# A change to a kernel

A Trainium2 kernel in Tile for eight cores. Each change is traced through the code before it is run; then its result is given, and at the end why.

## The inputs

From the reference program:

~~~python
D_MODEL = 1024
BATCH = 1
SEQ = 1024
DEPTH = 2
N_A_LAYERS = DEPTH // 2
N_B_LAYERS = DEPTH - N_A_LAYERS
HEAD_DIM = 64
MIX_WIDTH = D_MODEL
MEM_HEADS = 4
MEM_WIDTH = MEM_HEADS * HEAD_DIM
N_MEM = 256
LRU_WIDTH = MIX_WIDTH - MEM_WIDTH
LRU_BLOCKS = 6
LRU_BLOCK = LRU_WIDTH // LRU_BLOCKS
CONV_WIDTH = 4
LRU_C = 8.0
SWA_Q_HEADS = (MIX_WIDTH - MEM_WIDTH) // HEAD_DIM
SWA_KV_HEADS = 4
SWA_GROUP = SWA_Q_HEADS // SWA_KV_HEADS
KV_WIDTH = SWA_KV_HEADS * HEAD_DIM
WINDOW = 128
BLOCK = 128
ROPE_DIM = HEAD_DIM // 4
ROPE_THETA = 500000.0
D_FF = -(-8 * D_MODEL // (3 * 256)) * 256
A_IN_WIDTH = 2 * LRU_WIDTH + MEM_WIDTH
B_IN_WIDTH = SWA_Q_HEADS * HEAD_DIM + MEM_WIDTH
EPS = 1e-6
NEG_INF = -1e30
kernel_name = "hybrid_rglru_swa_sink_yoco"
_drawn_inputs = setup_float32
def setup_float32(seed: int = 0) -> dict:
    key = jax.random.key(0)
    ks = jax.random.split(key, 24)
    def nrm(k, shape, scale):
        return jax.random.normal(k, shape, dtype=jnp.float32) * scale
    def gain(k, shape):
        return 1.0 + 0.05 * jax.random.normal(k, shape, dtype=jnp.float32)
    u = jax.random.uniform(ks[14], (N_A_LAYERS, LRU_WIDTH), dtype=jnp.float32,
                           minval=0.81, maxval=0.998)
    a0 = jnp.sqrt(u)
    lru_lambda = jnp.log(a0) - jnp.log1p(-a0)
    return {
        "x": nrm(ks[0], (BATCH, SEQ, D_MODEL), 1.0),
        "mem": nrm(ks[1], (BATCH, N_MEM, D_MODEL), 1.0),
        "norm_mix_pre": gain(ks[2], (DEPTH, D_MODEL)),
        "norm_mix_post": gain(ks[3], (DEPTH, D_MODEL)),
        "norm_ffn_pre": gain(ks[4], (DEPTH, D_MODEL)),
        "norm_ffn_post": gain(ks[5], (DEPTH, D_MODEL)),
        "mem_norm": gain(ks[6], (D_MODEL,)),
        "w_mem_kv": nrm(ks[7], (DEPTH, D_MODEL, 2 * MEM_WIDTH), D_MODEL ** -0.5),
        "w_in_a": nrm(ks[8], (N_A_LAYERS, D_MODEL, A_IN_WIDTH), D_MODEL ** -0.5),
        "conv_w": nrm(ks[9], (N_A_LAYERS, CONV_WIDTH, LRU_WIDTH), CONV_WIDTH ** -0.5),
        "conv_b": nrm(ks[10], (N_A_LAYERS, LRU_WIDTH), 0.02),
        "w_gate_r": nrm(ks[11], (N_A_LAYERS, LRU_BLOCKS, LRU_BLOCK, LRU_BLOCK), LRU_BLOCK ** -0.5),
        "b_gate_r": nrm(ks[12], (N_A_LAYERS, LRU_WIDTH), 0.02),
        "w_gate_i": nrm(ks[13], (N_A_LAYERS, LRU_BLOCKS, LRU_BLOCK, LRU_BLOCK), LRU_BLOCK ** -0.5),
        "b_gate_i": nrm(ks[15], (N_A_LAYERS, LRU_WIDTH), 0.02),
        "lru_lambda": lru_lambda,
        "norm_kv": gain(ks[16], (D_MODEL,)),
        "w_kv_shared": nrm(ks[17], (D_MODEL, 2 * KV_WIDTH), D_MODEL ** -0.5),
        "w_in_b": nrm(ks[18], (N_B_LAYERS, D_MODEL, B_IN_WIDTH), D_MODEL ** -0.5),
        "sinks": nrm(ks[19], (N_B_LAYERS, SWA_Q_HEADS), 1.0),
        "w_out": nrm(ks[20], (DEPTH, MIX_WIDTH, D_MODEL), MIX_WIDTH ** -0.5),
        "w_ffn_in": nrm(ks[21], (DEPTH, D_MODEL, 2 * D_FF), D_MODEL ** -0.5),
        "w_ffn_out": nrm(ks[22], (DEPTH, D_FF, D_MODEL), D_FF ** -0.5),
    }
def setup_float32(seed=0):
    import zlib
    import numpy as np
    out = dict(_drawn_inputs(seed))
    spreads = {}
    factors = {'mem_norm': 2.816, 'b_gate_r': 8.0, 'b_gate_i': 7.689, 'sinks': 18.023, 'norm_kv': 7.444}
    for name, (base, spread) in spreads.items():
        noise = np.random.default_rng([zlib.crc32(name.encode()), seed]).standard_normal(out[name].shape)
        drawn = base * np.exp(spread * noise) if base else spread * noise
        out[name] = __import__('jax').numpy.asarray(drawn.astype(out[name].dtype))
    for name, factor in factors.items():
        out[name] = (out[name] * factor).astype(out[name].dtype)
    return out
def setup_inputs():
    return {k: jnp.asarray(v).astype(jnp.bfloat16) for k, v in setup_float32(0).items()}
~~~

## The kernel

This version passes the check below. Parts that the changes do not touch are left out, as marked.

~~~python
from contextlib import ExitStack
import numpy as np
import ml_dtypes
from concourse import bass, mybir
from concourse.libnrt import PhysicalAddress
from concourse.replica_groups import get_dma_mask_from_physical, logical_to_physical_core_id
BF = mybir.dt.bfloat16
F32 = mybir.dt.float32
ALU = mybir.AluOpType
ACTF = mybir.ActivationFunctionType
AX = mybir.AxisListType
POOL = mybir.EngineType.Pool
G8 = [list(range(8))]
EPS = 1e-6
D = 1024
# ... lines 16 to 20 left out
def _consts():
    bf = ml_dtypes.bfloat16
    ident = np.eye(128, dtype=np.float32).astype(bf)
# ... lines 24 to 51 left out
    cs, sn = np.cos(ang), np.sin(ang)
    rope = np.concatenate([cs, cs, sn, sn], axis=1).astype(np.float32)
    return ident, per, mask.astype(bf), rope
def kernel(tc, ins, outs):
# ... lines 56 to 65 left out
    const = es.enter_context(tc.sbuf_pool(name="const", bufs=1))
    wts = es.enter_context(tc.sbuf_pool(name="wts", bufs=1))
    ffw = es.enter_context(tc.sbuf_pool(name="ffw", bufs=1))
    act = es.enter_context(tc.sbuf_pool(name="act", bufs=1))
    rcv = es.enter_context(tc.sbuf_pool(name="rcv", bufs=1))
    psA = es.enter_context(tc.psum_pool(name="psA", bufs=8))
    def bankA(name="bA"):
        return psA.tile([128, 512], F32, name=name, tag="bA")
    def bankAh(name="bAh"):
        return psA.tile([128, 1024], BF, name=name, tag="bA")
    def mm(out, l, r, start, stop, **k):
        return nc.tensor.matmul(out, lhsT=l, rhs=r, start=start, stop=stop, **k)
# ... lines 78 to 81 left out
    def ld(out, in_, pace=0, after=None):
# ... lines 83 to 87 left out
        recent.append(i)
        return i
    carry_g = rcv.tile([128, 8, 6], F32, name="carry_g")
    rmix = rcv.tile([128, 2, D], BF, name="rmix")
    rhn = [rcv.tile([128, 8, 128], BF, name=f"rhn{l}") for l in range(2)]
# ... lines 93 to 98 stand in the diff
    nc.vector.memset(warm[:], 0.0)
    nc.scalar.preload_act_table_set("natural_log_exp_and_others")
    wz = const.tile([128, 512], BF, name="wz")
    nc.vector.memset(wz[:], 0.0)
    x2 = ma.tile([128, 2, D], BF, name="x2", tag="x2")
    xh = act.tile([128, D], BF, name="xh", tag="ho")
# ... lines 105 to 109 left out
    ident = const.tile([128, 128], BF, name="ident")
    sc(out=ident[:], in_=c_ident[:, :])
# ... lines 112 to 148 left out
    def load_gpost(i, after=None):
# ... lines 150 to 153 left out
    def load_win(l, after={}):
        win = ffw.tile([128, 8, 2, FH], BF, name=f"win{l}", tag="win")
        src = ins["w_ffn_in"][l].rearrange("(k p) c -> p k c", p=128)
        i = 0
        for (t0, n) in GROUPS:
            for g in range(2):
                for kh in range(4):
                    ld(win[:, kh * 2:kh * 2 + 2, g, t0 * 128:(t0 + n) * 128],
                       src[:, kh * 2:kh * 2 + 2, bass.ds(g * FF + hh * FH + t0 * 128, n * 128)], pace=3,
# ... lines 163 to 165 left out
    def load_wout(l, after=None):
        wout = ffw.tile([128, 11, D], BF, name=f"wou{l}", tag="wou")
        srco = ins["w_ffn_out"][l][bass.ds(hh * FH, FH), :].rearrange("(k p) c -> p k c", p=128)
        for a in range(0, 11, 2):
            b = min(a + 2, 11)
            ld(wout[:, a:b, :], srco[:, a:b, :], pace=2, after=after)
        return wout
# ... lines 173 to 177 left out
    nc.gpsimd.tensor_copy(identf[:], ident[:])
    zz = const.tile([128, 256], F32, name="zz")
    nc.gpsimd.memset(zz[:], 0.0)
    diag = const.tile([128, 12, 128], BF, name="diag")
    def columns(v, n, name):
        ps = bankAh()
        nc.tensor.transpose(ps[:, 0:n], v[:], ident[0:n, 0:n])
        o = const.tile([128, n], F32, name=name)
        nc.vector.tensor_copy(o[:], ps[:, 0:n])
        return o
    uid = [0]
# ... lines 189 to 195 stand in the diff
            w = s.shape[-1]
            nc.scalar.activation(junk[0:n, o:o + w], s, ACTF.Square, accum_out=ss[0:n, i:i + 1])
            o += w
        last_junk[0] = junk
        return ss
# ... lines 201 to 210 stand in the diff
        o = []
        for a, b in ((0, 5), (5, 8)):
            ps = bankAh()
            for k in range(a, b):
                nc.tensor.transpose(ps[:, (k - a) * n:(k - a + 1) * n], xn[0:n, k * 128:(k + 1) * 128], ident[0:n, 0:n])
            o.append(ps[:, 0:(b - a) * n].rearrange("p (k t) -> p k t", k=b - a))
        return o
    def gain_evac(out, ps, g):
        nc.vector.tensor_tensor(out, ps, g.unsqueeze(2).broadcast_to(list(ps.shape)), op=ALU.mult)
    def gain_evac2(out, ps, g, both=False):
        gain_evac(out[:, 0:5, :], ps[0], g[:, 0:5])
        if both:
            gain_evac(out[:, 5:8, :], ps[1], g[:, 5:8])
            return
        for k in range(5, 8):
            nc.scalar.activation(out[:, k, :], ps[1][:, k - 5, :], ACTF.Copy, scale=g[:, k:k + 1])
    def keep_warm(src, n):
        ps = bankA()
        for i in range(n):
# ... lines 230 to 242 stand in the diff
        return write
    def normed2(h):
        r = rstd_of([h[:, s] for s in PART])
        keep_warm(last_junk[0][:, 512:1024], 6)
        uid[0] += 1
        r32 = act.tile([128, 1], F32, name=f"rr{uid[0]}", tag="rs", bufs=8)
        xn = act.tile([128, D], BF, name=f"xn{uid[0]}", tag="xn", bufs=2)
        nc.vector.tensor_scalar(xn[:, 0:640], h[:, 0:640], r[:], 32.0, op0=ALU.mult, op1=ALU.mult)
        nc.gpsimd.tensor_scalar(r32[:], r[:], 32.0, None, op0=ALU.mult)
        nc.scalar.activation(xn[:, 640:1024], h[:, 640:1024], ACTF.Copy, scale=r32[:])
# ... lines 253 to 259 stand in the diff
        def p2p(sem, fn, n=256, eng=16):
            for arm in tc.SwitchCoreId([POOL], n=n):
                lg = arm.logical
                rank = lg % 8
                ps = arm.pa.phys
# ... lines 265 to 274 stand in the diff
                    pa = PhysicalAddress.from_phys(pd)
                    transfers.append(bass.RemoteDMATransfer(
# ... lines 277 to 283 stand in the diff
                for b in range(2):
                    mm(ps[b][:, c * 256:(c + 1) * 256], q_of(b, c), k_of(b, c), True, True)
            return ps
        def mem_soft(pool, ps, nm_, pr):
# ... lines 288 to 292 left out
            for u in range(4):
                nc.scalar.activation(pr[:, u, :], ps[u // 2][:, (u % 2) * 256:(u % 2 + 1) * 256], ACTF.Exp,
                                     bias=nm[:, u:u + 1], accum_out=sm[:, u:u + 1])
            return pr, sm
        def mem_scale(pr, sm):
            nc.vector.reciprocal(sm[:], sm[:])
            for u in range(4):
                nc.vector.tensor_scalar(pr[:, u, :], pr[:, u, :], sm[:, u:u + 1], None, op0=ALU.mult)
        def mem_out(pr, pT, v_of, out_of):
            pt = bankAh()
            for u in range(4):
                for m in range(2):
                    i = u * 2 + m
                    nc.tensor.transpose(pt[:, i * 128:(i + 1) * 128], pr[:, u, m * 128:(m + 1) * 128], ident[:])
# ... lines 307 to 314 left out
        def rows_diag(rs, widths, name):
            out = []
            for i, (r, w) in enumerate(zip(rs, widths)):
                dg = ma.tile([128, 128], F32, name=f"{name}d{i}", tag="dg", bufs=3)
                nc.vector.tensor_scalar(dg[0:w, 0:w], identf[0:w, 0:w], r[0:w], 32.0, op0=ALU.mult, op1=ALU.mult)
                out.append(dg)
            return out
        def rows(dgs, widths):
            ps = bankA()
            o = 0
            for dg, w in zip(dgs, widths):
                mm(ps[:, o:o + w], onesf[0:w, :], dg[0:w, 0:w], True, True)
# ... lines 327 to 330 left out
        pack = ffw.tile([128, 11, D], BF, name="pack", tag="wou")[:].rearrange("p a b -> p (a b)")
        hn = pack[:, 0:2080].rearrange("p (k t) -> p k t", k=8)
        xr = ma.tile([128, 3, 260], BF, name="xr")
        xc = ma.tile([128, 3, 256], BF, name="xc")
        memT = pack[:, 2080:4128].rearrange("p (k t) -> p k t", k=8)
        R0 = ma.tile([128, 260], F32, name="R0")
        keep_warm(wz[:], 9)
        rx = [None] * 3
        xt = []
        for t in range(2):
            rx[1 + t] = rstd_of([x2[:, t, :]])
            xt.append(transposed(x2[:, t, :]))
# ... lines 343 to 346 left out
        rx[0] = rstd_of([xh[0:3, :]], 3)
        hps = bankAh()
        for k in range(8):
# ... lines 350 to 355 stand in the diff
        sel = const.tile([128, 8, 3], F32, name="sel")
        nc.vector.tensor_scalar(sel[:], v8[:, :, 0:3], per[:, 74:75], None, op0=ALU.mult)
        nc.vector.scalar_tensor_tensor(sel[:], v8[:, :, 3:6], per[:, 75:76], sel[:], op0=ALU.mult, op1=ALU.add)
        cb, b_r, b_i, lam = (sel[:, 4 + i, :] for i in range(4))
        xr_ps = []
        def proj_xr(b):
            ps = bankA()
            for k in range(8):
                mm(ps[:, 0:259], wA[:, k, b * 128:(b + 1) * 128], hn[:, k, 0:259], k == 0, k == 7)
            xr_ps.append(ps)
        def scale_xr(b):
            nc.vector.tensor_tensor(xr[:, b, 0:259], xr_ps[b][:, 0:259], R0[:, 0:259], op=ALU.mult)
        dgx = rows_diag(rx, (3, 128, 128), "R0")
        for b in range(3):
            for j in range(4):
                i = j * 3 + b
                e = nc.gpsimd if (b, j) in ((1, 2), (1, 3), (2, 0), (2, 1), (2, 2), (2, 3)) else nc.vector
                e.tensor_scalar(diag[:, i, :], ident[:], sel[:, j, b:b + 1], None, op0=ALU.mult)
        rm = [None] * 2
        mt = [None] * 2
        def mem_in(t):
            mt[t] = transposed(mem[t][:])
# ... lines 378 to 386 stand in the diff
        nc.scalar.activation(l1[:], l1[:], ACTF.Ln, bias=1.0)
        nc.scalar.activation(R0[:, 0:3], psR[:, 0:3], ACTF.Copy, scale=per[:, 73:74])
        nc.scalar.copy(R0[:, 3:259], psR[:, 3:259])
        mem_in(1)
        nc.scalar.activation(warm[:], warm[:], ACTF.Tanh)
# ... lines 392 to 394 left out
        def f32tile(tag, name, **k):
            return act.tile([128, D], F32, name=name, tag=tag, **k)[:, 0:768].rearrange("p (b t) -> p b t", b=3)
        tr = ma.tile([128, 3, 256], BF, name="tr")
        ti = ma.tile([128, 3, 256], BF, name="ti")
        av = f32tile("h", "av", bufs=2)
# ... lines 400 to 406 stand in the diff
            ps2 = bankA()
            for j in range(4):
                mm(ps2[:, 0:256], diag[:, j * 3 + b, :], xr[:, b, j:j + 256], j == 0, j == 3)
            nc.vector.tensor_scalar(xc[:, b, :], ps2[:, 0:256], cb[:, b:b + 1], None, op0=ALU.add)
        def gates(b):
            ps = bankA()
            for gi in range(2):
                mm(ps[:, gi * 256:gi * 256 + 256], wg[:, gi, b, :], xc[:, b, :], True, True)
            nc.scalar.activation(tr[:, b, :], ps[:, 0:256], ACTF.Tanh, bias=hb[:, b:b + 1], scale=0.5,
                                 accum_out=srs[:, b:b + 1])
            nc.scalar.activation(av[:, b, :], tr[:, b, :], ACTF.Exp, bias=ls4[:, b:b + 1], scale=ls4[:, b:b + 1])
            nc.scalar.activation(ti[:, b, :], ps[:, 256:512], ACTF.Tanh, bias=hb[:, 3 + b:4 + b], scale=0.5)
        def gate_fin(b):
            m = mu[:, b, :]
            nc.vector.scalar_tensor_tensor(m, av[:, b, :], -1.0, av[:, b, :], op0=ALU.mult, op1=ALU.mult)
            nc.vector.tensor_scalar(m, m, -1.0, 1.0, op0=ALU.max, op1=ALU.add)
            nc.vector.scalar_tensor_tensor(uu[:, b, :], ti[:, b, :], 1.0, xc[:, b, :], op0=ALU.add, op1=ALU.mult)
        nc.vector.tensor_scalar(ls4[:], lam, 0.0, None, op0=ALU.min)
        nc.vector.tensor_tensor(ls4[:], ls4[:], l1[:], op=ALU.subtract)
        nc.vector.tensor_scalar(ls4[:], ls4[:], 4.0, None, op0=ALU.mult)
        scale_xr(0)
# ... lines 428 to 452 stand in the diff
        mqT = ma.tile([128, 256], F32, name="mqT")
        psk = bankA()
        for k in range(8):
            mm(psk[:, 0:256], wmk0[:, k, 0, :], memT[:, k, :], k == 0, k == 7)
# ... lines 457 to 476 stand in the diff
            nc.gpsimd.tensor_tensor(uu[:, b, :], uu[:, b, :], mu[:, b, :], op=ALU.mult)
        for b in range(3):
# ... lines 479 to 523 stand in the diff
                        mm(psw[t][n][:], yT[:, k, t * 128:(t + 1) * 128], wO[:, k, n * 512:(n + 1) * 512], False, True)
                        cps.append((nc.vector.tensor_copy if n == 0 else nc.scalar.copy)(part[:, t, HALF[n]], psw[t][n][:]))
            else:
                for t in range(2):
                    for n in range(2):
                        mm(psw[t][n][:], yT[:, k, t * 128:(t + 1) * 128], wO[:, k, n * 512:(n + 1) * 512], k == 3, False)
        p2p(S_MIX, lambda r: [(r - r % 2 + t, part[:, t, :], rmix[:, r % 2, :]) for t in range(2)], n=128)
        load_gpost(0, after=cl)
        win0 = load_win(0, after={12: cps[-2]})
        mkT1 = act.tile([128, 2, 256], BF, name="mkT1")
        mv1 = act.tile([128, 2, 256], BF, name="mv1")
        psk = bankA()
        for j in range(2):
            for k in range(8):
                mm(psk[:, j * 256:(j + 1) * 256], wM[:, k, j * 128:(j + 1) * 128], memT[:, k, :], k == 0, k == 7)
        psv = bankA()
        for t in range(2):
            for k in range(8):
                mm(psv[:, t * 256:(t + 1) * 256], memT[:, k, t * 128:(t + 1) * 128], wM[:, k, 256:512],
                   k == 0, k == 7)
# ... lines 544 to 557 stand in the diff
        h1 = act.tile([128, D], F32, name="h1", tag="h", bufs=2)
        post(0, lambda i: mixed[:, PART[i]], xo, [h1], parts=PART)
        def ffn(l, h_in, win, S_HN, S_FF, fp, later):
            xn = normed2(h_in)
# ... lines 562 to 567 stand in the diff
                if who == 1:
                    cc.wait_inc(S_HN, 16, acquire=[rhn[l][:]])
                mid = fp.tile([128, 11, 128], BF, name=f"mid{l}{who}")
                for (t0, n) in GROUPS:
                    pg = bankA()
                    pu = bankA()
                    for i in range(n):
                        f = (t0 + i) * 128
                        for g, ps in enumerate((pg, pu)):
                            for k in range(8):
                                m_ = mm(ps[:, i * 128:(i + 1) * 128], win[:, k, g, f:f + 128], src[:, k, :],
                                        k == 0, k == 7)
                                if wout is None:
                                    wout = later(m_)
                    sl = fp.tile([128, 512], BF, name="sl", tag="sl", bufs=2)
                    nc.scalar.activation(sl[:, 0:n * 128], pg[:, 0:n * 128], ACTF.Silu)
                    nc.vector.tensor_tensor(mid[:, t0:t0 + n, :].rearrange("p a b -> p (a b)"), sl[:, 0:n * 128],
                                            pu[:, 0:n * 128], op=ALU.mult)
                mids.append(mid)
            if l == 0:
# ... lines 588 to 603 stand in the diff
        L1 = {}
        def later0(m_):
            w = load_wout(0, after=m_)
# ... lines 607 to 609 left out
            wB = wts.tile([128, 8, 1024], BF, name="wB", tag="wA")
            for i in range(4):
                ld(wB[:, 2 * i:2 * i + 2], ins["w_in_b"][0].rearrange("(k p) c -> p k c", p=128)[:, 2 * i:2 * i + 2], pace=2)
            wO1 = wts.tile([128, 8, D], BF, name="wO1", tag="wO")
# ... lines 614 to 621 left out
            ld(snk[:], ins["sinks"][0:1, :].broadcast_to([128, 12]), pace=2)
            L1.update(wkv=wkv, wB=wB, wO1=wO1, rope=rope, msk=msk, snk=snk)
            return w
        with tc.sbuf_pool(name="ff0", bufs=1, reuse_waits="tile") as fp:
            f0 = ffn(0, h1, win0, S_HN0, S_FF0, fp, later0)
            load_gpost(2)
            win1 = load_win(1)
# ... lines 629 to 635 stand in the diff
            nc.gpsimd.tensor_copy(snf[:], snk[:])
            nc.gpsimd.tensor_scalar(nsk[:], snf[:], -1.0, None, op0=ALU.mult)
            r2 = rstd_of([h2b[:, s] for s in PART])
            xt = transposed(h2b[:])
            hk = mb.tile([128, 8, 128], BF, name="hk")
            hq = mb.tile([128, 8, 128], BF, name="hq")
            gain_evac2(hk, xt, g_kv)
            gain_evac2(hq, xt, g_mix[1])
            rk = mb.tile([128, 2], F32, name="rk")
            rops = mb.tile([128, 2, 32], F32, name="rops")
            for i, f in enumerate((32.0, 4.0)):
                nc.gpsimd.tensor_scalar(rk[:, i:i + 1], r2[:], f, None, op0=ALU.mult)
                nc.gpsimd.tensor_scalar(rops[:, i, :], rope[:], r2[:], f, op0=ALU.mult, op1=ALU.mult)
            def do_rope(ps, H, i, dst):
                A = mb.tile([128, 8, 16], F32, name="rA", tag="rA", bufs=2)
                B = mb.tile([128, 8, 16], F32, name="rB", tag="rB", bufs=2)
                A, B = A[:, 0:H], B[:, 0:H]
                nc.vector.tensor_tensor(A, ps[:, :, 0:16], rops[:, i, 0:16].unsqueeze(1).broadcast_to([128, H, 16]), op=ALU.mult)
                nc.vector.tensor_tensor(B, ps[:, :, 0:16], rops[:, i, 16:32].unsqueeze(1).broadcast_to([128, H, 16]), op=ALU.mult)
                nc.vector.tensor_tensor(dst[:, :, 0:8], A[..., 0:8], B[..., 8:16], op=ALU.subtract)
                nc.vector.tensor_tensor(dst[:, :, 8:16], A[..., 8:16], B[..., 0:8], op=ALU.add)
            heads = lambda ap: ap.rearrange("p (h d) -> p h d", d=64)
            def proj(src, w, c0, n):
                ps = bankA()
                for k in range(8):
                    mm(ps[:, 0:n], src[:, k, :], w[:, k, c0:c0 + n], k == 0, k == 7)
                return ps
            kvx = mb.tile([128, 768], BF, name="kvx")
            ksb = mb.tile([128, 256], BF, name="ksb")
# ... lines 665 to 694 stand in the diff
            sme = mb.tile([128, 16], F32, name="sme")
            es_ = mb.tile([128, 16], F32, name="es")
            rsm = mb.tile([128, 16], F32, name="rsm")
            osb = mb.tile([128, 1024], BF, name="osb")
            sps = {3: psc}
            def scores_own(i):
                ps = [bankA() for b in range(2)]
                sps[i] = ps
                for b in range(2):
                    mm(ps[b][:], ident[:], msk[:].unsqueeze(1).broadcast_to([128, 2, 256]), True, False, skip_group_check=True)
                scores_half(i, kvx, 128, False)
            def scores_half(i, kk, off, last):
                for c in range(2):
                    for b in range(2):
# ... lines 709 to 711 left out
                        mm(sps[i][b][:, o:o + 128], qT[b * 64:(b + 1) * 64, h // 2, :],
                           kk[b * 64:(b + 1) * 64, kv * 128:(kv + 1) * 128], False, last and c == 1, skip_group_check=True)
            def soft_max(i):
                for b in range(2):
                    cs_ = slice(4 * i + b, 4 * i + b + 3, 2)
                    nc.vector.tensor_reduce(nmx[:, cs_], sps[i][b][:].rearrange("p (h m) -> p h m", h=2), axis=AX.X,
                                            op=ALU.max, negate=True)
                if i < 3:
                    cs_ = slice(4 * i, 4 * i + 4)
                    nc.vector.tensor_tensor(nmx[:, cs_], nmx[:, cs_], nsk[:, cs_], op=ALU.min)
                    nc.gpsimd.tensor_tensor(es_[:, cs_], snf[:, cs_], nmx[:, cs_], op=ALU.add)
            def soft_exp(i):
# ... lines 724 to 728 left out
                if i < 3:
                    nc.scalar.activation(es_[:, 4 * i:4 * i + 4], es_[:, 4 * i:4 * i + 4], ACTF.Exp)
            def pv(i, eng):
                pt = bankAh()
                for u in range(4):
                    for m in range(2):
                        j = u * 2 + m
                        nc.tensor.transpose(pt[:, j * 128:(j + 1) * 128], prb[:, 4 * i + u, m * 128:(m + 1) * 128], ident[:])
                pT = mb.tile([128, 8, 128], BF, name="pT", tag="pT", bufs=2)
                eng(pT[:].rearrange("p a b -> p (a b)"), pt[:])
                cs_ = slice(4 * i, 4 * i + 4)
                if i < 3:
                    nc.gpsimd.tensor_tensor(sme[:, cs_], sme[:, cs_], es_[:, cs_], op=ALU.add)
                nc.vector.reciprocal(rsm[:, cs_], sme[:, cs_])
                po = bankA()
                for u in range(4):
                    kv = (4 * i + u) // 3
                    for m in range(2):
                        if i == 3:
                            v = mv1[:, m, u * 64:(u + 1) * 64]
                        else:
                            v = (rkv, kvx)[m][:, 512 + kv * 64:512 + (kv + 1) * 64]
                        mm(po[:, u * 64:(u + 1) * 64], pT[:, u * 2 + m, :], v, m == 0, m == 1)
                nc.vector.tensor_tensor(heads(osb[:, i * 256:(i + 1) * 256]), heads(po[:, 0:256]),
                                        rsm[:, cs_].unsqueeze(2).broadcast_to([128, 4, 64]), op=ALU.mult)
            def o_up(i, eng):
                ps = bankAh()
                for j in range(2):
# ... lines 757 to 785 stand in the diff
            o_up(0, nc.vector.tensor_copy)
            keep_warm(wz[:], 3)
            pv(2, nc.vector.tensor_copy)
            o_up(1, nc.scalar.copy)
            psm = [bankA() for n in range(2)]
            def w_out(j, n, first, last):
                mm(psm[n][:], oT[:, j, :], wO1[:, j, n * 512:(n + 1) * 512], first, last)
# ... lines 793 to 799 left out
            keep_warm(wz[:], 8)
            h3 = act.tile([128, D], F32, name="h3", tag="h", bufs=2)
            post(2, lambda i: psm[i][:], h2, [h3])
        def later1(m_):
            w = load_wout(1, after=m_)
            load_gpost(3)
            return w
# ... lines 807 to 815 stand in the diff
            out=outs[0][0, i * 256:(i + 1) * 256, :].rearrange("(r p) f -> p r f", p=128), in_=rout[:, 2 * i:2 * i + 2, :])
    es.close()
~~~

## The check

Each version is built for the chip and then run in the instruction-level simulator with its race detector on. The run must end, and the outputs must be finite and agree with the reference within bounds. A version can fail by a data race, a semaphore race, a deadlock, NaN or inf, wrong values, a read of memory that it has not written, or a refusal by the build. The simulator fills memory that was never written with NaN and refuses most reads of bytes that still belong to an earlier tile. Tile gives a tile its slot at its first write; tiles of one tag take their slots in the order in which the code first writes them, while other ready work may be reordered; a deadlock over slots is found when the kernel is built.

## Change 1, to the kernel above

~~~diff
--- before.py
+++ after.py
@@ -93,6 +93,9 @@
     rff = [rcv.tile([128, D], BF, name=f"rff{l}") for l in range(2)]
     rkv = rcv.tile([128, 768], BF, name="rkv")
     rout = rcv.tile([128, 8, D], BF, name="rout")
+    rdum = rcv.tile([128, 8], BF, name="rdum")
+    nc.vector.memset(rout[:, 0:5, :], 0.0)
+    nc.gpsimd.memset(rout[:, 5:8, :], 0.0)
     mes = ExitStack()
     ma = mes.enter_context(tc.sbuf_pool(name="mixa", bufs=1))
     warm = const.tile([128, 1], F32, name="warm")
@@ -189,7 +192,7 @@
     last_junk = [None]
     def sq_sum(src, n=128):
         uid[0] += 1
-        ss = act.tile([128, 2], F32, name=f"ss{uid[0]}", tag="ss", bufs=4)
+        ss = act.tile([128, 4], F32, name=f"ss{uid[0]}", tag="ss", bufs=4)
         junk = act.tile([128, D], BF, name=f"jk{uid[0]}", tag="jk", bufs=1)
         o = 0
         for i, s in enumerate(src):
@@ -201,10 +204,14 @@
     def rstd_of(src, n=128):
         ss = sq_sum(src, n)
         r = act.tile([128, 1], F32, name=f"rs{uid[0]}", tag="rs", bufs=8)
-        if len(src) == 2:
-            nc.gpsimd.tensor_scalar(ss[0:n, 0:1], ss[0:n, 0:1], ss[0:n, 1:2], float(D * EPS), op0=ALU.add, op1=ALU.add)
+        c = ss[0:n, 0:1]
+        if len(src) == 3:
+            nc.gpsimd.tensor_scalar(c, c, ss[0:n, 1:2], None, op0=ALU.add)
+        if len(src) == 1:
+            nc.gpsimd.tensor_scalar(c, c, float(D * EPS), None, op0=ALU.add)
         else:
-            nc.gpsimd.tensor_scalar(ss[0:n, 0:1], ss[0:n, 0:1], float(D * EPS), None, op0=ALU.add)
+            m = len(src) - 1
+            nc.gpsimd.tensor_scalar(c, c, ss[0:n, m:m + 1], float(D * EPS), op0=ALU.add, op1=ALU.add)
         nc.gpsimd.tensor_tensor(r[0:n], ss[0:n, 0:1], mhalf[0:n], op=ALU.pow)
         return r
     def transposed(xn, n=128):
@@ -230,13 +237,14 @@
             mm(ps[:, 0:src.shape[-1]], wz[:, 0:128], src, True, True)
     HALF = [slice(0, 512), slice(512, 1024)]
     PART = [slice(0, 640), slice(640, 1024)]
+    TRI = [slice(0, 512), slice(512, 768), slice(768, 1024)]
     def post(l, halves, base, outs_, parts=HALF):
-        r = rstd_of([halves(0), halves(1)])
+        r = rstd_of([halves(i) for i in range(len(parts))])
         gm = act.tile([128, D], F32, name=f"gm{l}", tag="pt", bufs=1)
         for i, s in enumerate(parts):
             nc.vector.scalar_tensor_tensor(gm[:, s], halves(i), 32.0, gpost[l][:, s], op0=ALU.mult, op1=ALU.mult)
-        def write(o):
-            for s in PART:
+        def write(o, which=(0, 1)):
+            for s in [PART[i] for i in which]:
                 nc.vector.scalar_tensor_tensor(o[:, s], gm[:, s], r[:], base[:, s], op0=ALU.mult, op1=ALU.add)
         for o in outs_:
             write(o)
@@ -253,7 +261,7 @@
         return xn
     with tc.collective(
         replica_groups=G8,
-        shared_outs=[carry_g[:], rmix[:], rhn[0][:], rhn[1][:], rff[0][:], rff[1][:], rkv[:], rout[:]],
+        shared_outs=[carry_g[:], rmix[:], rhn[0][:], rhn[1][:], rff[0][:], rff[1][:], rkv[:], rout[:], rdum[:]],
         sems=8,
     ) as cc:
         S_CAR, S_MIX, S_HN0, S_HN1, S_FF0, S_FF1, S_KV, S_OUT = cc.sems
@@ -265,10 +273,10 @@
                 used = 0
                 todo = fn(rank)
                 transfers = []
-                for (target, src, dst) in todo:
+                for (target, src, dst, *want_) in todo:
                     pd = logical_to_physical_core_id(lg - rank + target, arm.node_id_4 & 1, trn_type="TRN2")
                     free = get_dma_mask_from_physical(ps, pd) & ~used
-                    want = eng // len(todo)
+                    want = want_[0] if want_ else eng // len(todo)
                     es_ = [e for e in range(16) if free >> e & 1][:want]
                     m = sum(1 << e for e in es_)
                     used |= m
@@ -277,7 +285,8 @@
                         dma_engine_mask=m, srcs=[src],
                         dsts=[bass.Dst(dst, rid=pa.rid, pnc=pa.pnc, write_sem=sem.sem)],
                         alu_op=bass.HOSTGEN_ALU_COPY))
-                cc.remote_dma_fused(transfers)
+                if transfers:
+                    cc.remote_dma_fused(transfers)
         def mem_scores(pool, q_of, k_of, nm_):
             ps = [bankA() for b in range(2)]
             for c in range(2):
@@ -350,6 +359,7 @@
             nc.tensor.transpose(hps[:, k * 4:k * 4 + 3], xh[0:3, k * 128:(k + 1) * 128], ident[0:3, 0:3])
         gain_evac2(hn[:, :, 131:259], xt[1], g_mix[0])
         gain_evac(hn[:, :, 0:3], hps[:, 0:32].rearrange("p (k t) -> p k t", k=8)[:, :, 0:3], g_mix[0])
+        keep_warm(wz[:], 4)
         vec = columns(vB, 56, "vecB")
         g_mem = vec[:, 48:56]
         v8 = vec[:, 0:48].rearrange("p (g b) -> p g b", g=8)
@@ -378,9 +388,8 @@
             rm[t] = rstd_of([mem[t][:]])
         proj_xr(0)
         psR = rows(dgx, (3, 128, 128))
+        proj_xr(1)
         mem_in(0)
-        gain_evac(memT[:, 0:5, 0:128], mt[0][0], g_mem[:, 0:5])
-        proj_xr(1)
         l1 = const.tile([128, 3], F32, name="l1")
         nc.scalar.activation(l1[:], lam, ACTF.Abs)
         nc.scalar.activation(l1[:], l1[:], ACTF.Exp, scale=-1.0)
@@ -400,7 +409,6 @@
         uu = f32tile("h", "uu", bufs=2)
         mu = f32tile("pt", "mu")
         hl = f32tile("f", "hl")
-        pc = mu
         srs = ma.tile([128, 3], F32, name="srs")
         csend = ma.tile([128, 6], F32, name="csend")
         def conv(b):
@@ -428,25 +436,26 @@
         conv(0)
         scale_xr(1)
         proj_xr(2)
+        gates(0)
+        conv(1)
+        gain_evac(memT[:, 0:5, 0:128], mt[0][0], g_mem[:, 0:5])
+        scale_xr(2)
+        gates(1)
         gain_evac(memT[:, 5:8, 0:128], mt[0][1], g_mem[:, 5:8])
-        conv(1)
-        gates(0)
-        scale_xr(2)
         conv(2)
-        gates(1)
         gates(2)
         gain_evac(memT[:, 0:5, 128:256], mt[1][0], g_mem[:, 0:5])
         gate_fin(0)
         gain_evac(memT[:, 5:8, 128:256], mt[1][1], g_mem[:, 5:8])
         gate_fin(1)
-        gate_fin(2)
+        dgm = rows_diag(rm, (128, 128), "Rm")
         sg = ma.tile([128, 3], F32, name="sg")
         nc.vector.scalar_tensor_tensor(sg[:], srs[:], 256.0, ls4[:], op0=ALU.add, op1=ALU.mult)
         nc.scalar.activation(csend[:, 0:3], sg[:], ACTF.Exp)
+        gate_fin(2)
         nc.scalar.activation(mu, mu, ACTF.Sqrt, scale=0.25)
-        dgm = rows_diag(rm, (128, 128), "Rm")
         psRm = rows(dgm, (128, 128))
-        Rm = ma.tile([128, 260], F32, name="Rm")
+        Rm = act.tile([128, 260], F32, name="Rm")
         nc.vector.tensor_copy(Rm[:, 0:256], psRm[:, 0:256])
         mkT0 = ma.tile([128, 256], F32, name="mkT0")
         mv0 = ma.tile([128, 2, 128], BF, name="mv0")
@@ -457,20 +466,21 @@
         psq = bankA()
         for k in range(8):
             mm(psq[:, 0:256], wA[:, k, 768:896], hn[:, k, 3:259], k == 0, k == 7)
-        nc.vector.tensor_tensor(mkT0[:], psk[:, 0:256], Rm[:, 0:256], op=ALU.mult)
-        nc.vector.scalar_tensor_tensor(mqT[:], psq[:, 0:256], 0.125, R0[:, 3:259], op0=ALU.mult, op1=ALU.mult)
         gg = ma.tile([128, 3, 256], BF, name="gg")
         yT = ma.tile([128, 4, 256], BF, name="yT")
-        gts = []
         gps = []
-        for b in range(3):
+        def gate_proj(b):
             ps = bankA()
             for k in range(8):
                 mm(ps[:, 0:256], wA[:, k, 384 + b * 128:512 + b * 128], hn[:, k, 3:259], k == 0, k == 7)
             gps.append(ps)
-            if b == 0:
-                psc = mem_scores(ma, lambda b, c: mqT[b * 64:(b + 1) * 64, c * 128:(c + 1) * 128],
-                                 lambda b, c: mkT0[b * 64:(b + 1) * 64, :], "m0")
+        gate_proj(0)
+        nc.vector.tensor_tensor(mkT0[:], psk[:, 0:256], Rm[:, 0:256], op=ALU.mult)
+        nc.vector.scalar_tensor_tensor(mqT[:], psq[:, 0:256], 0.125, R0[:, 3:259], op0=ALU.mult, op1=ALU.mult)
+        psc = mem_scores(ma, lambda b, c: mqT[b * 64:(b + 1) * 64, c * 128:(c + 1) * 128],
+                         lambda b, c: mkT0[b * 64:(b + 1) * 64, :], "m0")
+        gate_proj(1)
+        gate_proj(2)
         nc.vector.tensor_tensor(mu[:, :, 0:1], mu[:, :, 0:1], per[:, 72:73].unsqueeze(1).broadcast_to([128, 3, 1]), op=ALU.max)
         nc.vector.tensor_tensor(uu[:, 0, :], uu[:, 0, :], mu[:, 0, :], op=ALU.mult)
         for b in (1, 2):
@@ -479,45 +489,45 @@
             nc.vector.tensor_tensor_scan(hl[:, b, :], av[:, b, :], uu[:, b, :], 0.0, op0=ALU.mult, op1=ALU.add)
         cl = nc.vector.tensor_copy(csend[:, 3:6].unsqueeze(2), hl[:, :, 255:256])
         inc = cc.remote_dma_broadcast_einops(carry_g[:], csend[:], remote_sem=S_CAR, repeat="R p f -> S p R f")
-        for b in range(3):
-            gt = ma.tile([128, 256], F32, name="gt", tag="gt", bufs=3)
-            nc.vector.tensor_tensor(gt[:], gps[b][:, 0:256], R0[:, 3:259], op=ALU.mult)
-            nc.scalar.activation(gg[:, b, :], gt[:], ACTF.Gelu_apprx_tanh)
         psv0 = bankA()
         for t in range(2):
             for k in range(8):
                 mm(psv0[:, t * 128:t * 128 + 128], memT[:, k, t * 128:(t + 1) * 128], wmk0[:, k, 1, :],
                    k == 0, k == 7)
+        keep_warm(wz[:], 8)
         pr, sm = mem_soft(ma, psc, "m0", pack[:, 4128:5152].rearrange("p (u m) -> p u m", u=4))
+        gts = []
+        for b in range(3):
+            gt = ma.tile([128, 256], F32, name="gt", tag="gt", bufs=3)
+            nc.vector.tensor_tensor(gt[:], gps[b][:, 0:256], R0[:, 3:259], op=ALU.mult)
+            gts.append(gt)
         for t in range(2):
             nc.vector.tensor_scalar(mv0[:, t, :], psv0[:, t * 128:t * 128 + 128], rm[t][:], 32.0,
                                     op0=ALU.mult, op1=ALU.mult)
-        hg = uu
-        nc.gpsimd.tensor_tensor(hg, hl, gg[:], op=ALU.mult)
         for b in range(3):
-            nc.vector.tensor_tensor_scan(pc[:, b, :], av[:, b, :], zz[:], 1.0, op0=ALU.mult, op1=ALU.add)
-        for b in range(3):
-            nc.vector.tensor_tensor(pc[:, b, :], pc[:, b, :], gg[:, b, :], op=ALU.mult)
+            nc.scalar.activation(gg[:, b, :], gts[b][:], ACTF.Gelu_apprx_tanh)
         mem_scale(pr, sm)
-        keep_warm(gg[:, 0:2, :].rearrange("p b t -> p (b t)"), 8)
+        keep_warm(pr[:, 0:2, :].rearrange("p u m -> p (u m)"), 2)
         mem_out(pr, pack[:, 5152:6176].rearrange("p (u m) -> p u m", u=8), lambda b, c, m: mv0[:, m, b * 64:(b + 1) * 64], yT[:, 3, :])
         cc.wait_inc(S_CAR, inc, acquire=[carry_g[:]])
         ca = ma.tile([128, 3, 8], F32, name="ca")
         cbt = ma.tile([128, 3, 8], F32, name="cbt")
         v3 = lambda o: per[:, o:o + 24].rearrange("p (b s) -> p b s", b=3)
         nc.vector.tensor_tensor(ca[:], carry_g[:, :, 0:3].rearrange("p s b -> p b s"), v3(0), op=ALU.mult)
+        nc.vector.tensor_tensor(cbt[:], carry_g[:, :, 3:6].rearrange("p s b -> p b s"), v3(48), op=ALU.mult)
         nc.vector.tensor_tensor(ca[:], ca[:], v3(24), op=ALU.add)
-        nc.vector.tensor_tensor(cbt[:], carry_g[:, :, 3:6].rearrange("p s b -> p b s"), v3(48), op=ALU.mult)
         cs = ma.tile([128, 3, 8], F32, name="cs")
         nc.vector.tensor_tensor_scan(cs[:].rearrange("p b s -> p (b s)"), ca[:].rearrange("p b s -> p (b s)"),
                                      cbt[:].rearrange("p b s -> p (b s)"), 0.0, op0=ALU.mult, op1=ALU.add)
         for b in range(3):
-            nc.vector.scalar_tensor_tensor(yT[:, b, :], pc[:, b, :], cs[:, b, 7:8], hg[:, b, :],
-                                           op0=ALU.mult, op1=ALU.add)
+            nc.vector.tensor_tensor_scan(hl[:, b, :], av[:, b, :], uu[:, b, :], cs[:, b, 7:8], op0=ALU.mult, op1=ALU.add)
+            nc.vector.tensor_tensor(yT[:, b, :], hl[:, b, :], gg[:, b, :], op=ALU.mult)
         part = ma.tile([128, 2, D], BF, name="part", tag="x2")
         cps = []
         psw = [[bankA() for n in range(2)] for t in range(2)]
         for k in (3, 0, 1, 2):
+            if k in (0, 1):
+                keep_warm(wz[:], 2)
             if k == 2:
                 for t in range(2):
                     for n in range(2):
@@ -544,14 +554,18 @@
         vec = columns(vC, 24, "vecC")
         g_ffn = [vec[:, 0:8], vec[:, 8:16]]
         g_kv = vec[:, 16:24]
-        nc.vector.tensor_tensor(mkT1[:], psk[:].rearrange("p (j t) -> p j t", j=2),
-                                Rm[:, 0:256].unsqueeze(1).broadcast_to([128, 2, 256]), op=ALU.mult)
+        r32m = act.tile([128, 2], F32, name="r32m")
         for t in range(2):
-            nc.vector.tensor_scalar(mv1[:, t, :], psv[:, t * 256:(t + 1) * 256], rm[t][:], 32.0,
-                                    op0=ALU.mult, op1=ALU.mult)
+            nc.gpsimd.tensor_scalar(r32m[:, t:t + 1], rm[t][:], 32.0, None, op0=ALU.mult)
+        Rm_, psk_, psv_ = Rm, psk, psv
+        def mem1_up():
+            nc.vector.tensor_tensor(mkT1[:], psk_[:].rearrange("p (j t) -> p j t", j=2),
+                                    Rm_[:, 0:256].unsqueeze(1).broadcast_to([128, 2, 256]), op=ALU.mult)
+            for t in range(2):
+                nc.scalar.activation(mv1[:, t, :], psv_[:, t * 256:(t + 1) * 256], ACTF.Copy, scale=r32m[:, t:t + 1])
         cc.wait_inc(S_MIX, 16, acquire=[rmix[:]])
         mes.close()
-        keep_warm(wz[:], 8)
+        keep_warm(wz[:], 14)
         mixed = act.tile([128, D], F32, name="mixed", tag="f")
         for s in PART:
             nc.vector.tensor_tensor(mixed[:, s], rmix[:, 0, s], rmix[:, 1, s], op=ALU.add)
@@ -562,6 +576,8 @@
             hT = fp.tile([128, 8, 128], BF, name=f"hT{l}")
             gain_evac2(hT, transposed(xn), g_ffn[l])
             p2p(S_HN, lambda r: [(r ^ 1, hT[:], rhn[l][:])], n=128)
+            if l == 0:
+                mem1_up()
             mids = []
             wout = None
             for who, src in enumerate((hT, rhn[l])):
@@ -588,16 +604,17 @@
                 nc.scalar.preload_act_table(ACTF.Exp)
             fpart = fp.tile([128, D], BF, name=f"fp{l}")
             def outp(mid, evac):
-                for n in range(2):
+                for c in TRI:
+                    w = c.stop - c.start
                     ps = bankA()
                     for k in range(11):
-                        mm(ps[:], mid[:, k, :], wout[:, k, n * 512:(n + 1) * 512], k == 0, k == 10)
-                    evac(n, ps[:])
-            outp(mids[1], lambda n, ps: nc.scalar.copy(fpart[:, HALF[n]], ps))
+                        mm(ps[:, 0:w], mid[:, k, :], wout[:, k, c], k == 0, k == 10)
+                    evac(c, ps[:, 0:w])
+            outp(mids[1], lambda c, ps: nc.scalar.copy(fpart[:, c], ps))
             p2p(S_FF, lambda r: [(r ^ 1, fpart[:], rff[l][:])], n=128)
             cc.wait_inc(S_FF, 16, acquire=[rff[l][:]])
             f = act.tile([128, D], F32, name=f"f{l}", tag="f")
-            outp(mids[0], lambda n, ps: nc.vector.tensor_tensor(f[:, HALF[n]], ps, rff[l][:, HALF[n]], op=ALU.add))
+            outp(mids[0], lambda c, ps: nc.vector.tensor_tensor(f[:, c], ps, rff[l][:, c], op=ALU.add))
             if l == 0:
                 keep_warm(wz[:], 8)
             return f
@@ -629,7 +646,7 @@
         wkv, wB, wO1, rope, msk, snk = (L1[k] for k in ("wkv", "wB", "wO1", "rope", "msk", "snk"))
         h2 = act.tile([128, D], F32, name="h2", tag="h", bufs=2)
         h2b = act.tile([128, D], BF, name="h2b", tag="xn", bufs=2)
-        write_h = post(1, lambda i: f0[:, HALF[i]], h1, [h2b])
+        write_h = post(1, lambda i: f0[:, TRI[i]], h1, [h2b], parts=TRI)
         with tc.sbuf_pool(name="mixb", bufs=1, reuse_waits="tile") as mb:
             snf = mb.tile([128, 12], F32, name="snf")
             nsk = mb.tile([128, 12], F32, name="nsk")
@@ -665,30 +682,38 @@
             qsb = mb.tile([128, 1024], BF, name="qsb")
             qT = mb.tile([128, 8, 128], BF, name="qT")
             oT = mb.tile([128, 8, 128], BF, name="oT")
+            def q_up(j0, j1, eng):
+                ps = bankAh()
+                for j in range(j0, j1):
+                    nc.tensor.transpose(ps[:, (j - j0) * 128:(j - j0 + 1) * 128], qsb[:, j * 128:(j + 1) * 128], ident[:])
+                eng(qT[:, j0:j1, :].rearrange("p a b -> p (a b)"), ps[:, 0:(j1 - j0) * 128])
+            def q_in(ps, c0):
+                nc.vector.tensor_scalar(qsb[:, c0:c0 + 256], ps[:, 0:256], rk[:, 1:2], None, op0=ALU.mult)
+                do_rope(heads(ps[:, 0:256]), 4, 1, heads(qsb[:, c0:c0 + 256]))
             psk = proj(hk, wkv, 0, 256)
+            write_h(h2, (0,))
             nc.vector.tensor_scalar(ksb[:], psk[:, 0:256], rk[:, 0:1], None, op0=ALU.mult)
             do_rope(heads(psk[:, 0:256]), 4, 0, heads(ksb[:]))
             psv = proj(hk, wkv, 256, 256)
             nc.scalar.activation(kvx[:, 512:768], psv[:, 0:256], ACTF.Copy, scale=rk[:, 0:1])
-            psm_ = proj(hq, wB, 768, 256)
-            nc.scalar.activation(qsb[:, 768:1024], psm_[:, 0:256], ACTF.Copy, scale=rk[:, 1:2])
+            write_h(h2, (1,))
+            psq0 = proj(hq, wB, 0, 256)
             kt = bankAh()
             for n in range(4):
                 for d in range(2):
                     nc.tensor.transpose(kt[d * 64:(d + 1) * 64, n * 128:(n + 1) * 128], ksb[:, n * 64:(n + 1) * 64], ident[:])
             nc.vector.tensor_copy(kvx[:, 0:512], kt[:, 0:512])
             p2p(S_KV, lambda r: [((r + 1) % 8, kvx[:], rkv[:])], n=256, eng=8)
-            write_h(h2)
-            def q_up(j0, j1, eng):
-                ps = bankAh()
-                for j in range(j0, j1):
-                    nc.tensor.transpose(ps[:, (j - j0) * 128:(j - j0 + 1) * 128], qsb[:, j * 128:(j + 1) * 128], ident[:])
-                eng(qT[:, j0:j1, :].rearrange("p a b -> p (a b)"), ps[:, 0:(j1 - j0) * 128])
+            q_in(psq0, 0)
+            psq1 = proj(hq, wB, 256, 256)
+            q_in(psq1, 256)
+            psm_ = proj(hq, wB, 768, 256)
+            nc.scalar.activation(qsb[:, 768:1024], psm_[:, 0:256], ACTF.Copy, scale=rk[:, 1:2])
+            psq2 = proj(hq, wB, 512, 256)
             q_up(6, 8, nc.scalar.copy)
             psc = mem_scores(mb, lambda b, c: qT[b * 64:(b + 1) * 64, 6 + c, :],
                              lambda b, c: mkT1[b * 64:(b + 1) * 64, c, :], "m1")
-            psq0 = proj(hq, wB, 0, 512)
-            psq1 = proj(hq, wB, 512, 256)
+            q_up(0, 4, nc.vector.tensor_copy)
             prb = ffw.tile([128, 11, D], BF, name="pack1", tag="wou")[:].rearrange("p a b -> p (a b)")[:, 0:4096].rearrange(
                 "p (h m) -> p h m", h=16)
             nmx = mb.tile([128, 16], F32, name="nmx")
@@ -757,29 +782,25 @@
                     nc.tensor.transpose(ps[:, j * 128:(j + 1) * 128], osb[:, (2 * i + j) * 128:(2 * i + j + 1) * 128], ident[:])
                 eng(oT[:, 2 * i:2 * i + 2, :].rearrange("p a b -> p (a b)"), ps[:, 0:256])
             soft_max(3)
+            scores_own(0)
             soft_exp(3)
-            nc.scalar.activation(qsb[:, 0:512], psq0[:], ACTF.Copy, scale=rk[:, 1:2])
-            do_rope(heads(psq0[:]), 8, 1, heads(qsb[:, 0:512]))
-            q_up(0, 4, nc.vector.tensor_copy)
-            scores_own(0)
-            nc.vector.tensor_scalar(qsb[:, 512:768], psq1[:, 0:256], rk[:, 1:2], None, op0=ALU.mult)
-            do_rope(heads(psq1[:, 0:256]), 4, 1, heads(qsb[:, 512:768]))
-            scores_own(1)
+            q_in(psq2, 512)
             cc.wait_inc(S_KV, 8, acquire=[rkv[:]])
             scores_half(0, rkv, 0, True)
             soft_max(0)
             soft_exp(0)
+            q_up(4, 6, nc.vector.tensor_copy)
+            scores_own(1)
             scores_half(1, rkv, 0, True)
-            q_up(4, 6, nc.vector.tensor_copy)
-            pv(3, nc.vector.tensor_copy)
             soft_max(1)
             soft_exp(1)
+            pv(3, nc.vector.tensor_copy)
             scores_own(2)
             scores_half(2, rkv, 0, True)
             keep_warm(wz[:], 3)
-            pv(0, nc.scalar.copy)
             soft_max(2)
             soft_exp(2)
+            pv(0, nc.vector.tensor_copy)
             o_up(3, nc.vector.tensor_copy)
             keep_warm(wz[:], 3)
             pv(1, nc.vector.tensor_copy)
@@ -807,9 +828,20 @@
         with tc.sbuf_pool(name="ff1", bufs=1, reuse_waits="tile") as fp:
             f1 = ffn(1, h3, win1, S_HN1, S_FF1, fp, later1)
         ho = act.tile([128, D], BF, name="ho", tag="ho")
-        post(3, lambda i: f1[:, HALF[i]], h3, [ho])
+        post(3, lambda i: f1[:, TRI[i]], h3, [ho], parts=TRI)
         man.__exit__(None, None, None)
-        inc = cc.remote_dma_broadcast_einops(rout[:], ho[:], remote_sem=S_OUT, repeat="R p f -> S p R f")
+        inc = 32
+        def last(step):
+            def fn(r):
+                todo = []
+                if step == 0:
+                    todo.append((0, ho[:], rout[:, r, :], 4))
+                if r != 0:
+                    todo.append((r, wz[:, 0:8], rdum[:], (12, 16, 4)[step]))
+                return todo
+            return fn
+        for step in range(3):
+            p2p(S_OUT, last(step), n=256)
         cc.wait_inc(S_OUT, inc, acquire=[rout[:]])
     for i in range(4):
         (nc.sync if i % 2 == 0 else nc.scalar).dma_start(
~~~

### Trace

1. The diff in order.
   - `rdum` [128,8] BF is added, and `rout` gets two memsets.
   - `ss` widens to 4 columns, and `rstd_of` takes 1, 2 or 3 pieces.
   - `TRI` is added. `post` follows `parts`, and `write` takes `which`.
   - `shared_outs` gains `rdum`. `p2p` takes an optional engine count and skips an empty list.
   - `keep_warm` calls are added or moved.
   - Layer 0: `proj_xr(1)`, `gates`, `conv` and the `memT` evacuations are reordered (tag bA). `Rm` moves from `ma` to `act`.
   - `pc` and `hg` go; a second scan overwrites `hl`.
   - `mkT1` and `mv1` are evacuated later, through `mem1_up`.
   - `outp` works in three column pieces.
   - Layer 1: the q projection is split in three, and `write_h` in two.
   - The last broadcast becomes three `p2p` steps on `S_OUT`.

2. `rstd_of`. With three pieces, `c = c + ss1`, then m = 2 and `c = c + ss2 + D*EPS`. With two, m = 1 gives the old formula. With one, only the constant is added. The `TRI` widths 512+256+256 fill `junk` to 1024. `ss` has columns 0 to 2 written before they are read.

3. `post` with `TRI`. `gm` is written over all 1024 columns in three pieces. `write` reads it by `PART`: columns 0:640 span two of those pieces, and both are written first. `write_h(h2, (0,))` and `write_h(h2, (1,))` together cover `h2` before `post(2, ..., h2, ...)`.

4. Layer 0 banks, tag bA, eight slots, numbered from `proj_xr(0)`: X0=0, psR=1, X1=2, M0=3,4, M1=5,6, C0=7, X2=8, G0=9, C1=10, G1=11, C2=12, G2=13; each is counted, as the strictest case, against the tile eight before it. Can one need a bank that only its own successor frees?
   - In that count X2 needs X0, which `scale_xr(0)` frees. C1 needs X1, freed by `scale_xr(1)`.
   - G1 needs bank 3, read by the `memT[:, 0:5, 0:128]` evacuation just ahead of `scale_xr(2)`. C2 needs bank 4, evacuated just before `conv(2)`.
   - G2 needs bank 5, whose evacuation is written after `gates(2)`. That evacuation depends on `mt[1][0]` and `g_mem`, not on G2. VectorE ahead of it holds only conv(2)'s add, which needs C2. No cycle.
   - psRm=14 needs 6, psk=15 needs 7, psq=16 needs 8, gate_proj(0)=17 needs 9, psc=18,19 need 10,11, then 20,21 need 12,13. All of those have readers that do not depend on the newcomer.
   - psv0=22 needs psRm, and the warm bank 23 needs psk, read by the `mkT0` multiply.

5. The recurrence. Formerly `yT = pc*cs + hg`, with `pc` the running product times `gg`. Now `hl` is scanned again from initial `cs[:, b, 7:8]`, then multiplied by `gg`. The linear recurrence makes these equal. `uu` must survive: the removed `hg = uu` overwrote it, and no printed line now writes it between the scans. `cl` reads `hl[:, :, 255:256]` before the second scan overwrites `hl`; both are local tile accesses, so the write-after-read is tracked. The initial operand is an SBUF [128,1] F32 pointer scalar, on the same partitions as its inputs; the Trainium skill's Vector page counts `tensor_tensor_scan` among the instructions with a pointer scalar.

6. `keep_warm(pr[:, 0:2, :]...)` gives 512 BF columns written by the exponentials and scaled by `mem_scale`. Output is 512 F32, one bank. `gts` has three slots for three tiles.

7. `mem1_up`. `psk_`, `psv_` and `Rm_` keep the layer-0 objects although the names `psk` and `psv` are reused. Does anything die first? `mes.close()` ends `ma`, and `Rm` is now in `act`. `r32m` reads `rm` on GpSimd from SBUF. Banks: psk=a, psv=a+1, vec=a+2, two warm banks, two transposes to a+6, pg=a+7, and pu=a+8; even if pu had to take psk's bank, `mem1_up` releases it and precedes `pg` and `pu` in the code. It closes. `mv1` on ScalarE reads PSUM and multiplies by 32·r as before.

8. `outp`: three banks per call, widths 512, 256 and 256, within one bank each. `fpart` and `f` are covered exactly to 1024.

9. Layer 1 banks, counted in the same strictest way: psk=0, psv=1, psq0=2, kt=3, psq1=4, psm_=5, psq2=6, q_up=7, psc=8,9, q_up(0,4)=10, scores_own(0)=11,12, q_up(4,6)=13, scores_own(1)=14,15, pv(3)=16,17, scores_own(2)=18,19, warm=20, pv(0)=21,22, o_up=23.
   - 10 needs psq0, read by `q_in`. 12 needs psq1, likewise. 14 needs psq2, whose `q_in` comes before.
   - 19 needs 11, freed by `soft_exp(0)`. 22 needs 14, freed by `soft_exp(1)`.
   `q_up(0,4)` follows q columns 0:512. `q_up(4,6)` follows `q_in(psq2, 512)` and precedes `scores_own(2)`. The rope takes H=4 with matching slices.

10. The last exchange. In step 0, rank 0 has one entry with 4 engines. Rank 5 has `(0, ho, rout[:, 5, :], 4)` and `(5, wz, rdum, 12)`: 4+12 = 16 engines, disjoint through `used`. Step 1 sends 16 to self, step 2 sends 4. Rank 0 has empty lists there, and `if transfers:` skips the call. Counts: core 0 receives 8×4 = 32, and core 5 receives 12+16+4 = 32. Each wait of 32 needs every increment. That assumes the masks offer 4 engines to core 0 and 16 to self; the mask function's body is not shown.

11. `rout` on core 0 is memset long before; could a remote write pass it? The memsets precede the collective that lists `rout`, and remote `ho` follows the carry exchange with core 0. All eight rows are then delivered. On cores 1 to 7 `rout` stays zero, so their output is finite zeros. Whether the check reads those copies is not in the printed lines; the memset and the dummy traffic fit one core's output being read.

12. `rdum`: three remote DMAs of one core write the same 2 KiB. Are they ordered? The Trainium skill's DMA page states that two DMAs on the same engines are not ordered without a completion wait. No printed line places a wait between steps. However, `dsts=[bass.Dst(dst, ...)]` names the local tile `rdum` in each instruction, where Tile can record a write after a write. Whether it does for a remote destination is unprinted. Bytes are identical zeros and nothing reads `rdum`, so values cannot suffer.

13. Space: 1040 B for `Rm` moves pools, with 16 B for `rdum` and 8 B for `r32m` per partition. Growth is small.

14. Weighing: the compute reordering closes by bank counts and operand tracking. The riskiest new access is the repeated write of `rdum`, closed only if the `Dst` naming it is tracked; next are the zero outputs on cores 1 to 7. The semaphore sums agree at 32 everywhere. The forecast leans to a pass, with a race on `rdum` as the main alternative.

Verdict before the run: it passes the check (chance of passing: 60 in 100).

### Result

The version failed with a data race.

~~~text
concourse.bass_interp.WorkerRaceCondition: Worker process crashed during simulation: 2 (exit code 1), 8 (exit code 1)
Worker 2 raised bass_rust.RaceCondition: Multi-core race on rdum_122: prior op issued by core 1, current op issued by core 1 (detected on core 1)
WRITE(rdum_122) without proper synchronization with prior op WRITE(rdum_122) that updates collective_7_88 to 12, but this WRITE only waited on collective_7_88 >= 0.
Prior Instruction I-3152 :  PL RemoteDMAHostgenTriggerAnt wait:S[monotonic_255]>=R[Pool_monotonic_255_cnt] out=[dt.bfloat16@rout_121_set+1024:[[8192, 128], [1, 1024]], dt.bfloat16@rdum_122_set:[[8, 128], [1, 8]]] in=[dt.bfloat16@ho_3129_set:[[1024, 128], [1, 1024]], dt.bfloat16@wz_131_set:[[512, 128], [1, 8]]] local_sem_update=SyncUpdate(sync_type='semaphore', id=128, ant_name='DMAHOSTGEN0_88', update_mode='sem-add-imm', update_value=16, update_reg=None) dma_engine_masks=[15, 65520] alu_ops=[0, 0] n_srcs=[1, 1] n_dsts=[1, 1] dst_core_ids=[4, 5] dst_routing_ids=[0, 0] dst_write_sems=[108, 108]  [cut]
Current Instruction I-3408 :  PL RemoteDMAHostgenTriggerAnt wait:S[monotonic_255]>=R[Pool_monotonic_255_cnt] out=[dt.bfloat16@rdum_122_set:[[8, 128], [1, 8]]] in=[dt.bfloat16@wz_131_set:[[512, 128], [1, 8]]] local_sem_update=SyncUpdate(sync_type='semaphore', id=130, ant_name='DMAHOSTGEN1_88', update_mode='sem-add-imm', update_value=16, update_reg=None) dma_engine_masks=[65535] alu_ops=[0] n_srcs=[1] n_dsts=[1] dst_core_ids=[5] dst_routing_ids=[0] dst_write_sems=[108] dst_write_sem_names=['collective_7_88'] src_core_ids=[256] src_read_sems=[256] src_read_sem_names=['']  layer=timed_kernel
Prior Instruction Traceback:
File "kernel.py", line 844, in kernel
p2p(S_OUT, last(step), n=256)
File "kernel.py", line 289, in p2p
cc.remote_dma_fused(transfers)
~~~

## Trying a fix

Step 12 found it: core 1's step 0 send (I-3152, mask 65520, 12 engines) and step 1 send (I-3408, mask 65535) both write `rdum_122` on core 1; the latter waited only for `collective_7_88 >= 0`, not 12. Each step needs its own bytes.

~~~diff
--- before.py
+++ after.py
@@ -94,5 +94,5 @@
     rkv = rcv.tile([128, 768], BF, name="rkv")
     rout = rcv.tile([128, 8, D], BF, name="rout")
-    rdum = rcv.tile([128, 8], BF, name="rdum")
+    rdum = rcv.tile([128, 3, 8], BF, name="rdum")
     nc.vector.memset(rout[:, 0:5, :], 0.0)
     nc.gpsimd.memset(rout[:, 5:8, :], 0.0)
@@ -838,5 +838,5 @@
                     todo.append((0, ho[:], rout[:, r, :], 4))
                 if r != 0:
-                    todo.append((r, wz[:, 0:8], rdum[:], (12, 16, 4)[step]))
+                    todo.append((r, wz[:, 0:8], rdum[:, step, :], (12, 16, 4)[step]))
                 return todo
             return fn
~~~

The three self-writes land in disjoint columns 0:8, 8:16 and 16:24, so none needs an order against another. The engine counts stay 12+16+4 = 32, and core 0 still receives 8×4 = 32. `rdum` grows from 16 to 48 bytes per partition. The remaining risks are a second fault, in `rout` or in the numerics, that the race hid, and a tight SBUF total. Disjoint rows of `rout` and `rmix` already rely on the same separation. Chance of passing: 85 in 100.

The patched version passed the check.

The run confirms that separate columns of `rdum` end the race and that it hid no second fault in this check; the patched version was not run on a chip. The patch cures the overlap and adds no order, for 32 more bytes per partition. "Each step needs its own bytes" is too strong: a wait that Pool itself passes between the steps and that counts the earlier write would also order the writes.

## Why change 1 failed

Two remote writes to the same bytes by different instructions, as here, need a wait between them that counts the first. The rule is the message's, and the Trainium skill's DMA page agrees. Before the change there was no `rdum`, and the last exchange was one broadcast.

All three writes carry zeros from `wz`, and no printed line reads `rdum`. On a chip either order leaves the same bytes, so only the checker objects.

The trace in hindsight. Step 12 reached the exact place, then let `dsts=[bass.Dst(dst, ...)]` count as possible ordering because Tile might record a write after a write. That was not checked against what such a record could wait on: completion at the receiver is signalled through `write_sem=sem.sem`, and the printed steps announce no count on `S_OUT` until `cc.wait_inc` after the loop. That wait acquires `rout`, not `rdum`. Its remark that the values cannot suffer holds, but a race is a failure of the check in itself. Step 14 then called the pair the riskiest access, "closed only if" tracked, yet forecast a pass.

Step 10's arithmetic stands: 12+16+4 = 32, and the patched version passed with those counts unchanged. Step 9's numbering holds too.

To carry over. When the same bytes of a remote destination are written several times, look for a wait that the later write's engine passes between the writes and that counts the earlier write, or give each write its own bytes. Without either, equal bytes and a correct final count do not keep the race detector from refusing the overlapping writes.
